# A change to a kernel

A Trainium2 kernel in Tile. Each change is traced through the code before it is run; then its result is given, and at the end why.

## The inputs

From the reference program:

~~~python
D_MODEL = 1024
BATCH = 1
SEQ = 256
DEPTH = 2
D_MIX = D_MODEL
HEAD_DIM = 64
DIFF_HEADS = D_MIX // 256
DIFF_QK_DIM = HEAD_DIM
DIFF_V_DIM = 2 * HEAD_DIM
DSA_HEADS = D_MIX // 256
DSA_DIM = HEAD_DIM
IDX_HEADS = D_MIX // 128
IDX_DIM = HEAD_DIM
FOX_HEADS = D_MIX // 256
FOX_DIM = HEAD_DIM
DIFF_WIDTH = DIFF_HEADS * DIFF_V_DIM
DSA_WIDTH = DSA_HEADS * DSA_DIM
FOX_WIDTH = FOX_HEADS * FOX_DIM
DSA_TOPK_MAX = 256
Q_BLOCK = 128
ROPE_THETA = 10000.0
LN_EPS = 1e-5
SUBLN_EPS = 1e-5
NEG_INF = -1e30
DEEPNORM_ALPHA = (2 * DEPTH) ** 0.25
DEEPNORM_BETA = (8 * DEPTH) ** -0.25
IDX_WEIGHT_SCALE = (IDX_HEADS * IDX_DIM) ** -0.5
VALUE_COLS = ('diff_v', 'dsa_v', 'fox_v')
IN_WIDTH = sum(n for _, n in IN_SPLITS)
CTX_LEN = 256
GRID_W = 64
EPS = 1e-6
D_CONV = 512
CONV_WIDTH = 31
GLA_HEADS = 4
GLA_DK = 64
GLA_DV = 128
GLA_QK = GLA_HEADS * GLA_DK
GLA_V = GLA_HEADS * GLA_DV
GLA_RANK = 16
GLA_GATE_NORM = 16.0
GLA_CHUNK = 64
ATT_HEADS = 8
ATT_KV_HEADS = 2
ATT_HD = 64
def setup_inputs(seed=0):
    out = dict(first_inputs(seed))
    for name, value in second_inputs(seed + 1).items():
        if name != "x":
            out[name + "_2"] = value
    return out
def setup_inputs(seed=0):
    import zlib
    import numpy as np
    out = dict(_drawn_inputs(seed))
    spreads = {}
    factors = {'b_f': 64.0,
     'lam_q1': 4.398,
     'lam_k1': 4.757,
     'lam_q2': 5.287,
     'g_subln': 8.0,
     'norm_g_2': 8.0,
     'b_mod_2': 6.679,
     'b_in_2': 8.0,
     'conv_dw_b_2': 8.0,
     'conv_ln_g_2': 8.0,
     'conv_ln_b_2': 8.0,
     'gla_b_gate_2': 8.0,
     'gla_norm_g_2': 8.0,
     'q_norm_g_2': 8.0,
     'k_norm_g_2': 8.0}
    for name, (base, spread) in spreads.items():
        noise = np.random.default_rng([zlib.crc32(name.encode()), seed]).standard_normal(out[name].shape)
        drawn = base * np.exp(spread * noise) if base else spread * noise
        out[name] = jnp.asarray(drawn.astype(out[name].dtype))
    for name, factor in factors.items():
        out[name] = (out[name] * factor).astype(out[name].dtype)
    return out
~~~

## The kernel

This version passes the check below. Parts that the changes do not touch are left out, as marked.

~~~python
import itertools
import math
from contextlib import ExitStack
import numpy as np
import concourse.bass as bass
import concourse.tile as tile
from concourse import mybir
from concourse._compat import with_exitstack
F32 = mybir.dt.float32
F32R = mybir.dt.float32r
BF = mybir.dt.bfloat16
I32 = mybir.dt.int32
# ... lines 13 to 36 left out
def units1():
# ... lines 38 to 43 left out
    u['F'] = [(f'F{2 * i + m}', 0, 8, [(SPL1[n][0] + 128 * m, 128)])
              for i, n in enumerate(('fox_q', 'fox_k')) for m in range(2)]
# ... lines 46 to 51 left out
def pack(w, units):
    parts = []
    for _, k0, kk, cols in units:
        blk = w.reshape(-1, 128, w.shape[1])[k0:k0 + kk]
        blk = np.concatenate([blk[:, :, a:a + n] for a, n in cols], axis=2)
        parts.append(np.ascontiguousarray(blk.transpose(1, 0, 2)).reshape(-1))
    return np.concatenate(parts)
def unit_table(prefix, units, base):
    t = []
    for key, _, kk, cols in units:
        n = ncols(cols)
        t.append((prefix + key, base, kk, n))
# ... lines 64 to 67 left out
class Ctx:
    pass
class WStream:
    def __init__(self, g, table, looks, f32, fills):
        self.g, self.table = g, table
        self.idx = {t[0]: i for i, t in enumerate(table)}
# ... lines 74 to 79 left out
    def _dma(self):
# ... lines 81 to 84 left out
        t = g.sp.tile([128, kk * n], F32, name=f'wr_{key}', tag='wraw', bufs=g.RAW)
        self.last = self.loads[key] = g.nc.sync.dma_start(t, src[off:off + 128 * kk * n].rearrange("(p n) -> p n", p=128))
# ... lines 87 to 95 left out
        wh = g.sp.tile([128, kk * n], F32R, name=f'wh_{key}', tag='wh', bufs=g.WB)
# ... lines 97 to 144 left out
def split_out(g, hi, lo, src, scale=1.0, scalar_ap=None):
    nc = g.nc
    sc = scalar_ap if scalar_ap is not None else scale
    nc.scalar.activation(hi, src, AF.Copy if scalar_ap is None else AF.Identity, scale=sc)
# ... lines 149 to 153 left out
def block1(g, l, xTh, xTl, xtok, W, last, pre_out=lambda: None, hold=None, each=None):
    nc, sp, pp = g.nc, g.sp, g.pp
# ... lines 156 to 159 left out
    def gemm(key, n, post, nch=4, seq=False):
        ps = [pp.tile([128, 512], F32, name=f'g{l}{key}{tb}', tag='gm', bufs=g.GM) for tb in range(2)]
        def part(tb, js):
            for j in js:
                wh, wl = W.get(f'{l}{key}{j}')
                nk = wh.shape[1]
                for kk in range(nk):
                    k = (KA[j] if key == 'A' else nk * j) + kk
# ... lines 168 to 183 left out
    def transp(src, n, dst, name, scale):
        ps = pp.tile([128, 4, 128], F32, name=name + 'tp', tag='at', bufs=g.AT)
# ... lines 186 to 197 left out
    def post_a(ps, tb):
# ... lines 199 to 203 left out
        pt = pp.tile([128, 3, 128], F32, name=f'at{l}{tb}', tag='at', bufs=g.AT)
# ... lines 205 to 214 left out
    def idx_scores(tb):
        K = 128 * (tb + 1)
# ... lines 217 to 221 left out
        for o in range(0, 8, 2 * hpb):
            two = [pp.tile([128, hpb, K], F32, name=f'is{l}{tb}{o + p}', tag='at', bufs=g.AT) for p in range(2)]
# ... lines 224 to 228 left out
        for hs, ps in banks:
            rl = g.t2([128, hpb, K], f'ir{l}{tb}{hs[0]}')
            nc.scalar.activation(rl, ps, AF.Relu)
            for j, h in enumerate(hs):
                if cur is None:
# ... lines 234 to 255 left out
    def attend(tb, nh, first, score, v_of, width, name, out):
        K = 128 * (tb + 1)
        nk = tb + 1
# ... lines 259 to 261 left out
        banks = [pp.tile([128, n, K], F32, name=f'{name}s{p}', tag='at', bufs=g.AT) for p in range(2)]
# ... lines 263 to 267 left out
        es, eTs = [], []
        for hs, ps in zip(heads, banks):
# ... lines 270 to 272 left out
            for j, h in enumerate(hs):
                last = nc.scalar.activation(e[:, j, :], ps[:, j, :], AF.Exp, bias=nb[:, j:j + 1],
                                            accum_out=sums[:, h:h + 1])
            es.append(e)
        for p in range(2):
            pT = pp.tile([128, n, nk, 128], F32, name=f'{name}t{p}', tag='at', bufs=g.AT)
            for j in range(n):
                for b in range(nk):
                    t = nc.tensor.transpose(pT[:, j, b, :], es[p][:, j, tbs[b]], idf)
                    if last is not None:
                        g.wait(t, last)
                        last = None
            eT = g.tq([128, n, nk, 128], f'{name}T{p}')
            copied = nc.scalar.copy(eT, pT)
            eTs.append(eT)
        po = pp.tile([128, nh, width], F32, name=name + 'po', tag='at', bufs=g.AT)
        for hs, eT in zip(heads, eTs):
            for j, h in enumerate(hs):
                for b in range(nk):
                    for i in range(2):
                        r = slice(64 * i, 64 * i + 64)
                        m = nc.tensor.matmul(po[r, h, :], eT[:, j, b, r], v_of(h, b), start=b == 0, stop=b == nk - 1)
                        if copied is not None:
                            g.wait(m, copied)
                            copied = None
        out(po, sums)
    def mask_causal(ps):
        n, K = ps.shape[1], ps.shape[2]
        nc.tensor.matmul(ps[:, :, K - 128:K], idb, msk[:, None, :].to_broadcast([128, n, 128]), start=True, stop=False,
                         skip_group_check=True)
    def add(ps, a, b):
        nc.tensor.matmul(ps, a, b, start=False, stop=True, skip_group_check=True)
    def dsa(tb, sel):
        def first(ps, hs, K):
            nc.tensor.matmul(ps, idb, sel[:, None, :K].to_broadcast([128, len(hs), K]), start=True, stop=False,
                             skip_group_check=True)
# ... lines 309 to 311 left out
        def out(po, sums):
            rc = sp.tile([128, 4], F32, name=f'drc{l}{tb}', tag='rc', bufs=4)
            nc.vector.reciprocal(rc, sums)
            nc.vector.tensor_mul(mixed[:, tb, 512:768].rearrange("p (h d) -> p h d", d=64), po,
# ... lines 316 to 322 left out
    def scalars():
# ... lines 324 to 330 left out
        nc.scalar.activation(le, ls, AF.Exp)
# ... lines 332 to 337 left out
    def diff(tb, nlam):
        K, nk = 128 * (tb + 1), tb + 1
        po = pp.tile([128, 4, 128], F32, name=f'dfo{l}{tb}', tag='at', bufs=g.AT)
# ... lines 341 to 343 left out
        for h0 in range(0, 4, hpg):
            es, nbs = [], []
            banks = [pp.tile([128, hpg, K], F32, name=f'df{l}{tb}{h0}{m}', tag='at', bufs=g.AT) for m in range(2)]
# ... lines 347 to 352 left out
            for m in range(2):
# ... lines 354 to 356 left out
                for j in range(hpg):
                    nc.scalar.activation(e[:, j, :], ps[:, j, :], AF.Exp, bias=nb[:, j:j + 1],
                                         accum_out=sums[:, h0 + j, m:m + 1])
                es.append(e)
            hsl = slice(h0, h0 + hpg)
            nc.vector.reciprocal(rcs[:, hsl, :], sums[:, hsl, :])
            pT = pp.tile([128, hpg, nk, 128], F32, name=f'dft{l}{tb}{h0}', tag='at', bufs=g.AT)
            for j in range(hpg):
# ... lines 365 to 367 left out
                last = nc.vector.scalar_tensor_tensor(es[0][:, j, :], es[1][:, j, :], c, es[0][:, j, :], op0=OP.mult,
                                                      op1=OP.add)
            for j in range(hpg):
                for b in range(nk):
                    t = nc.tensor.transpose(pT[:, j, b, :], es[0][:, j, tbs[b]], idf)
                    if last is not None:
                        g.wait(t, last)
                        last = None
            eT = g.tq([128, hpg, nk, 128], f'dfT{l}{tb}{h0}')
            nc.scalar.copy(eT, pT)
            for j in range(hpg):
                h = h0 + j
                for b in range(nk):
                    nc.tensor.matmul(po[:, h, :], eT[:, j, b, :], dv[:, b, 128 * h:128 * h + 128], start=b == 0,
                                     stop=b == nk - 1)
        ss = sp.tile([128, 4], F32, name=f'dss{l}{tb}', tag='dss', bufs=2)
        sq = g.t2([128, 128], f'dsq{l}{tb}')
        for h in range(4):
            nc.scalar.activation(sq, po[:, h, :], AF.Square, scale=rcs[:, h, 0:1], accum_out=ss[:, h:h + 1])
# ... lines 387 to 389 left out
        nc.vector.tensor_mul(mixed[:, tb, 0:512].rearrange("p (h d) -> p h d", d=128), po,
                             f[:, :, None].to_broadcast([128, 4, 128]))
    def fox_gates():
# ... lines 393 to 399 left out
        nc.scalar.activation(u, u, AF.Exp)
# ... lines 401 to 411 left out
        ps = pp.tile([4, 256], F32, name=f'fc{l}', tag='at', bufs=g.AT)
# ... lines 413 to 420 left out
    def fox(tb):
# ... lines 422 to 426 left out
        def first(ps, hs, K):
            mask_causal(ps)
            for j, h in enumerate(hs):
# ... lines 430 to 433 left out
        def out(po, sums):
            rc = sp.tile([128, 4], F32, name=f'frc{l}{tb}', tag='rc', bufs=4)
            nc.vector.reciprocal(rc, sums)
            nc.vector.tensor_mul(mixed[:, tb, 768:1024].rearrange("p (h d) -> p h d", d=64), po,
# ... lines 438 to 451 left out
        tg = g.t2([128, 512], f'tg{l}{c}{tb}')
        nc.scalar.activation(tg, ps, AF.Tanh, scale=0.5)
        nc.vector.scalar_tensor_tensor(gates[:, tb, 512 * c:512 * c + 512], tg, 1.0, ps, op0=OP.add, op1=OP.mult)
    def gate(c, tb):
        sg = gates[:, tb, 512 * c:512 * c + 512]
        nc.vector.tensor_mul(sg, sg, mixed[:, tb, 512 * c:512 * c + 512])
        pt = pp.tile([128, 4, 128], F32, name=f'mt{l}{c}{tb}', tag='at', bufs=g.AT)
# ... lines 459 to 474 left out
        I=lambda: gemm('I', 512, lambda ps, tb: silu(1, ps, tb)),
# ... lines 476 to 488 left out
    if last:
# ... lines 490 to 497 left out
    g.after(nc.sync.dma_start(lrow, g.lnrow(l)), W.loads.get(f'{l}O00', W.last))
    lrow = [lrow[:, 0:1024], lrow[:, 1024:2048]]
    s2 = [sp.tile([128, 2], F32, name=f's2{l}{tb}', tag='s2', bufs=2) for tb in range(2)]
    def norm(tb):
        y = mixed[:, tb, :]
        nm = sp.tile([128, 1], F32, name=f'nm{l}{tb}', tag='nm', bufs=2)
# ... lines 504 to 508 left out
        nc.vector.scalar_tensor_tensor(t, y, nm, lrow[0], op0=OP.add, op1=OP.mult)
        r = rsqrt(g, ss, 1, 1.0 / 1024, 1e-5, f'ln{l}{tb}')
        for c in range(2):
            cs = slice(512 * c, 512 * c + 512)
            nc.vector.scalar_tensor_tensor(y[:, cs], t[:, cs], r, lrow[1][:, cs], op0=OP.mult, op1=OP.add)
            if not last:
# ... lines 515 to 525 left out
    def flip(y, tb, c, nm='y'):
        pt = pp.tile([128, 4, 128], F32, name=f'{nm}t{l}{tb}{c}', tag='at', bufs=g.AT)
# ... lines 528 to 552 left out
    if last:
# ... lines 554 to 611 left out
def mod_stream(g, l, W):
    nc, sp, pp = g.nc, g.sp, g.pp
    for s in MORDER:
        ps = pp.tile([128, 256], F32, name=f'mod{l}{s}', tag='gm', bufs=g.GM)
        for k in range(8):
# ... lines 617 to 620 left out
            if k < 7:
                yield
        r = sp.tile([128, 256], F32, name=f'modr{l}{s}', tag='tg', bufs=TG)
        nc.scalar.copy(r, ps)
        pt = pp.tile([128, 2, 4, 2], F32, name=f'modt{l}{s}', tag='at', bufs=g.AT)
# ... lines 626 to 635 left out
        yield
def norm_prep(g, l, seqs, hT, a, n):
    nc, sp, pp = g.nc, g.sp, g.pp
    nm = f'np{l}{seqs[0][1]}{a}'
    nb, ns = n // 128, len(seqs)
    ss = pp.tile([128, ns * nb], F32, name=nm + 'ss', tag='at', bufs=g.AT)
    nk = 512 // n
    for j, (sT, w) in enumerate(seqs):
        pr = g.t2([128, 2, 256], f'{nm}pr{j}')
        for i in range(8 // nk):
            q = g.t2([128, nk, n], f'{nm}q{j}{i}')
            nc.scalar.activation(q, sT[:, nk * i:nk * i + nk, a:a + n], AF.Square)
# ... lines 648 to 653 left out
            if nk == 4:
# ... lines 655 to 661 left out
    rb = pp.tile([128, ns * n], F32, name=nm + 'rb', tag='at', bufs=g.AT)
    for c in range(ns * nb):
        nc.tensor.matmul(rb[:, 128 * c:128 * c + 128], y[:, c:c + 1].to_broadcast([128, 128]), g.idf, start=True, stop=True)
    for j, (sT, w) in enumerate(seqs):
        ts = slice(256 * w + a, 256 * w + a + n)
        for k in range(0, 8, nk):
            x = g.t2([128, nk, n], f'{nm}x{j}{k}')
            for i in range(nk):
# ... lines 670 to 677 left out
def block2(g, l, hT, res_of, W, out=None, then=lambda x: None):
    nc, sp, pp = g.nc, g.sp, g.pp
# ... lines 680 to 688 left out
    tgt = lambda nm: sp.tile([128, NT], F32, name=f'{nm}_{l}', tag='tg', bufs=TG)
    hTh, hTl = hT
    def fm(key, ts=tks):
        wh, wl = W.get(f'{l}{key}')
# ... lines 693 to 714 left out
    def row(nm, n, parts=128):
        t = sp.tile([parts, n], F32, name=f'{nm}_{l}', tag='row', bufs=g.ROW)
        g.after(nc.sync.dma_start(t, g.rowsrc[nm](l)), W.last)
# ... lines 718 to 720 left out
    av2 = av[:, 0:528].rearrange("p (t a d) -> p t a d", t=4, a=2)
    nc.gpsimd.memset(av2[:, :, :, 64:65], 1.0)
    k12 = k8('k12', [128, 2, 2, 512], F32R)
    nc.gpsimd.memset(k12[64:128, 1].bitcast(F32), 0.0)
    nc.vector.tensor_copy(k12[64:72, 1], g.ones[64:72, 0:1, None].to_broadcast([8, 2, 512]))
    lrT = sp.tile([98, 512], F32R, name=f'lrT{l}', tag='lrT', bufs=1)
# ... lines 727 to 749 left out
    def post_k(ps, tb):
# ... lines 751 to 755 left out
        nc.vector.tensor_add(av2[:, tb, :, 0:64], ps[:, 160:288].rearrange("p (a d) -> p a d", a=2),
                             akvb[:, 160:288].rearrange("p (a d) -> p a d", a=2))
        kb = kl[:, 0:128]
        pt = pp.tile([96, 128], F32, name=f'lrt{l}{tb}', tag='at', bufs=g.AT)
# ... lines 760 to 772 left out
        pt = pp.tile([128, 128], F32, name=f'akt{l}{tb}', tag='at', bufs=g.AT)
        nc.tensor.transpose(pt, kb, idf)
        ts = slice(128 * tb, 128 * tb + 128)
        for i in range(2):
            nc.scalar.copy(k12[0:64, :, i, ts], pt[64 * i:64 * i + 64, None, :].to_broadcast([64, 2, 128]))
        nc.scalar.copy(k12[64:128, 0, 1, ts], pt[64:128])
        nc.vector.tensor_sub(k12[64:128, 0, 0, ts], pt[0:64], k12[0:64, 0, 0, ts].bitcast(F32))
        nc.vector.tensor_sub(k12[64:128, 0, 1, ts], pt[64:128], k12[64:128, 0, 1, ts].bitcast(F32))
# ... lines 781 to 787 left out
        if tb < 2:
            gain(qb, 8, 0)
        else:
            rope2(qb, 8, tb - 2, 0, f'q{tb}')
        nc.vector.tensor_mul(qtok[:, tb - TB[0]].rearrange("p (h d) -> p h d", d=64), qb.rearrange("p (h d) -> p h d", d=64),
                             qsl[:, :, None].to_broadcast([128, 8, 64]))
    aoT = k8('aoT', [128, 4, NT])
    if full:
        tm('AKV', 3, (0, 1), 288, post_k)
        tm('AQ', 4, (0, 1), 512, post_q)
        tm('AKV', 3, (2, 3), 288, post_k, seq=full)
        tm('BQ', 4, (2, 3), 512, post_q, seq=full)
    else:
        tm('AQ', 4, (2, 3), 512, post_q)
        tm('AKV', 3, (2, 3), 288, post_k)
        tm('AKV', 3, (0, 1), 288, post_k)
    NS = NT // 256
    upad, ucv = [], []
    for i in range(4):
        pv = fm(f'Va{i}')
        pg = fm(f'Vb{i}')
        up = sp.tile([128, NS, 286], F32, name=f'up{l}{i}', tag='up', bufs=g.UP)
        upad.append(up)
        nc.gpsimd.memset(up[:, :, 0:15], 0.0)
        nc.gpsimd.memset(up[:, :, 271:286], 0.0)
        tg = tgt(f'vt{i}')
        nc.scalar.activation(tg, pg, AF.Tanh, scale=0.5, bias=hb[:, blk('glu', i)])
        mid = up[:, :, 15:271]
        nc.scalar.activation(mid, pv.rearrange("p (s t) -> p s t", t=256), AF.Identity, scale=0.5, bias=hb[:, blk('val', i)])
        nc.vector.scalar_tensor_tensor(mid, tg.rearrange("p (s t) -> p s t", t=256), 1.0, mid, op0=OP.add, op1=OP.mult)
    dw = g.dw[l]
    def conv_taps():
        for i in range(4):
            ucv.append(sp.tile([128, NT], F32, name=f'ucv{l}{i}', tag='up', bufs=g.UP))
            o = ucv[i].rearrange("p (s t) -> p s t", t=256)
            for j in range(31):
                src = upad[i][:, :, j:j + 256]
                if j == 0:
                    yield nc.vector.tensor_scalar(o, src, dw[:, i, 0:1], g.dwb[l][:, i:i + 1], op0=OP.mult, op1=OP.add)
                else:
                    yield nc.vector.scalar_tensor_tensor(o, src, dw[:, i, j:j + 1], o, op0=OP.mult, op1=OP.add)
    taps = conv_taps()
    def some_taps(n, anchor):
        for _ in range(n):
            t = next(taps, None)
            if t is not None:
                g.after(t, anchor)
    def scores(tb, kv):
        nm = f'at{l}{tb}{kv}'
        K = 256 if tb < 2 else 512
        q = qtok[:, tb - TB[0]].rearrange("p (h d) -> p h d", d=64)
        qd = g.t2([128, 4, 2, 64], nm + 'qd')
        nc.scalar.copy(qd, q[:, 4 * kv:4 * kv + 4, None, :].to_broadcast([128, 4, 2, 64]))
        pq = pp.tile([128, 4, 128], F32, name=nm + 'q', tag='at', bufs=g.AT)
        for h in range(4):
            nc.tensor.transpose(pq[:, h, :], qd[:, h].rearrange("p a d -> p (a d)"), idf)
        q1 = g.tq([128, 4, 128], nm + 'q1', F32R)
        q2 = g.tq([128, 4, 128], nm + 'q2', F32R)
        nc.scalar.copy(q1, pq)
        nc.vector.tensor_sub(q2[0:64], pq[0:64], q1[0:64].bitcast(F32))
        nc.gpsimd.memset(q2[64:128].bitcast(F32), 0.0)
        mx = sp.tile([128, 4], F32, name=nm + 'mx', tag='mx', bufs=6)
        yield q1, q2
        n = 512 // K
        for h in range(0, 4, n):
            ps = pp.tile([128, n, K], F32, name=f'{nm}s{h}', tag='at', bufs=g.AT)
            for j in range(n):
                nc.tensor.matmul(ps[:, j, :], q1[:, h + j, :], k12[:, 0, kv, 0:K], start=True, stop=False)
                nc.tensor.matmul(ps[:, j, :], q2[:, h + j, :], k12[:, 1, kv, 0:K], start=False, stop=True)
            nc.vector.tensor_reduce(mx[:, h:h + n], ps, axis=AX.X, op=OP.max)
            if h + n < 4:
                yield
        ms = sp.tile([128, 2, 4], F32R, name=nm + 'ms', tag='nb', bufs=6)
        nc.vector.tensor_scalar(ms[:, 0], mx, -1.0, None, op0=OP.mult)
        nc.vector.scalar_tensor_tensor(ms[:, 1], mx, -1.0, ms[:, 0].bitcast(F32), op0=OP.mult, op1=OP.subtract)
        pm = pp.tile([8, 128], F32, name=nm + 'mt', tag='at', bufs=g.AT)
        nc.tensor.transpose(pm, ms.bitcast(F32).rearrange("p a h -> p (a h)"), idf)
        some_taps(TAPS[l], nc.vector.tensor_mul(q2[64:72], pm[:, None, :].to_broadcast([8, 4, 128]),
                                                g.hm[0:8, :, None].to_broadcast([8, 4, 128])))
        yield
# ... lines 868 to 888 stand in the diff
        nc.vector.tensor_mul(o.rearrange("p (h d) -> p h d", d=64), po[:, :, 0:64], rc.to_broadcast([128, 4, 64]))
        pt = pp.tile([128, 2, 128], F32, name=nm + 'ot', tag='at', bufs=g.AT)
        for i in range(2):
            nc.tensor.transpose(pt[:, i, :], o[:, 128 * i:128 * i + 128], idf)
        c = 128 * tb - T0
        nc.scalar.activation(aoT[:, 2 * kv:2 * kv + 2, c:c + 128], pt, AF.Copy, scale=0.5)
        yield
    prev = iter(())
    for tb, kv in [(tb, kv) for tb in TB for kv in range(2)]:
        nxt = scores(tb, kv)
        qs = next(nxt)
        for st in range(4):
            next(prev, None)
            next(nxt, None)
        prev = weigh(tb, kv, *qs)
    for _ in prev:
        pass
    qkT = k8('qkT', [128, 4, 512])
    for mb in range(2):
        ps = fm(f'GK{mb}', ts=slice(0, 512))
        nc.scalar.activation(qkT[:, 2 + mb, :], ps, AF.Identity, bias=b_all[:, blk('gk', mb)])
    for mb in range(2):
        ps = fm(f'GQ{mb}')
        nc.scalar.activation(qkT[:, mb, tks], ps, AF.Identity, scale=0.125, bias=g.bq8[l][:, mb:mb + 1])
    gv = k8('gv', [128, 4, 512])
    for t in ((0, 1), (2, 3)):
        tm('GV', 4, t, 512, lambda ps, tb: nc.vector.tensor_add(gv[:, tb, :], ps, gvb), seq=t[0] == 0)
    st2 = g.t2([128, 2, 2, 128], f'sts{l}')
    sts = [st2[:, d] for d in range(2)]
    w3 = g.tq([98, 512], f'w3{l}', F32R)
    nc.scalar.copy(w3, wup)
    nc.vector.scalar_tensor_tensor(w3[64:98], wup[64:98], g.zc[64:98, 0:1], w3[64:98].bitcast(F32), op0=OP.mult,
                                   op1=OP.subtract)
    def gla(part):
        need_o = full or part == 1
        tsl = slice(256 * part, 256 * part + 256)
        gw = k8(f'gw{part}', [128, 2048]) if part else gw0
        of = gw[:, 0:1024].rearrange("p (t h e) -> p t h e", t=2, h=4)
        qs, kis, befores = [], [], []
        la = [t2(f'la{part}{tb}') for tb in range(2)]
        me, zs = [t2(f'me{part}{tb}') for tb in range(2)], []
        for tb in range(2):
            z = pp.tile([128, 512], F32, name=f'z{l}{part}{tb}', tag='at', bufs=g.AT)
            c = 256 * part + 128 * tb
            nc.tensor.matmul(z, lrT[:, c:c + 128], w3, start=True, stop=True)
            nc.scalar.activation(me[tb], z, AF.Abs)
            zs.append(z)
            ex = nc.scalar.activation(me[tb], me[tb], AF.Exp, scale=-1.0)
        for tb in range(2):
            ln = nc.scalar.activation(me[tb], me[tb], AF.Ln, bias=1.0)
            g.after(ln, ex)
            nc.vector.scalar_tensor_tensor(la[tb], zs[tb], 0.0, me[tb], op0=OP.min, op1=OP.subtract)
        for d in range(2):
            nm = f'gl{l}{part}{d}'
            cum = pp.tile([128, 2, 256], F32, name=nm + 'cum', tag='at', bufs=g.AT)
            for pr in range(2):
                for tb in range(2):
                    c0 = 256 * d + 128 * pr
                    nc.tensor.matmul(cum[:, pr, 128 * tb:128 * tb + 128], la[tb][:, c0:c0 + 128], g.gmask[:, d, :],
                                     start=True, stop=True)
            last = sp.tile([128, 2, 4], F32, name=nm + 'last', tag='glast', bufs=2)
            cum4 = cum.rearrange("p r (c t) -> p r c t", t=64)
            nc.vector.tensor_copy(last, cum4[:, :, :, 0 if d else 63])
            dec = sp.tile([128, 2, 4], F32, name=nm + 'dec', tag='gdec', bufs=2)
            nc.scalar.activation(dec, last, AF.Exp, scale=1.0 / 16)
            r3 = lambda t: t.rearrange("p (r t) -> p r t", r=2)
            ks = t2(nm + 'ks')
            nc.vector.tensor_sub(ks.rearrange("p (r c t) -> p r c t", r=2, c=4),
                                 last[:, :, :, None].to_broadcast([128, 2, 4, 64]), cum4)
            nc.scalar.activation(ks, ks, AF.Exp, scale=1.0 / 16)
            nc.vector.tensor_mul(r3(ks), r3(ks), qkT[:, 2:4, tsl])
            if need_o:
                qi, ki = r3(t2(nm + 'qi')), r3(t2(nm + 'ki'))
                nc.scalar.activation(qi, cum, AF.Exp, scale=1.0 / 16)
                nc.scalar.activation(ki, cum, AF.Exp, scale=-1.0 / 16)
                nc.vector.tensor_mul(qi, qi, qkT[:, 0:2, tsl])
                nc.vector.tensor_mul(ki, ki, qkT[:, 2:4, tsl])
            pt = pp.tile([128, 2, 2, 128], F32, name=nm + 'ktp', tag='at', bufs=g.AT)
            for tb in range(2):
                for pr in range(2):
# ... lines 969 to 971 left out
            pc = [pp.tile([128, 2, 2, 128], F32, name=f'{nm}c{par}', tag='at', bufs=g.AT) for par in range(2)]
# ... lines 973 to 982 left out
            for i, c in enumerate(order):
# ... lines 984 to 987 left out
                if before[i] is None:
# ... lines 989 to 993 left out
            befores.append([before[order.index(c)] for c in range(4)])
            if need_o:
                qs.append(qi)
                kis.append(ki)
        if not need_o:
            return
        nm = f'gl{l}{part}'
        am = []
        pas = [pp.tile([128, 2, 4, 64], F32, name=f'{nm}a{hf}', tag='at', bufs=g.AT) for hf in range(2)]
# ... lines 1003 to 1012 left out
        for hf in range(2):
            pa = pas[hf]
            a, b = [t2(f'{nm}am{hf}{d}').rearrange("p (a c t) -> p a c t", a=4, c=2) for d in range(2)]
            for d, t in enumerate((a, b)):
# ... lines 1017 to 1019 left out
            am.append(a.rearrange("p a c t -> p a (c t)"))
        pos = [pp.tile([128, 2, 2, 128], F32, name=f'{nm}o{hf}', tag='at', bufs=g.AT) for hf in range(2)]
        for hf in range(2):
            for i in range(4):
                tb, pr = divmod(i, 2)
                h = 2 * pr + hf
                nc.tensor.matmul(pos[hf][:, tb, pr, :], am[hf][:, 2 * tb + pr, :],
                                 gv[:, 2 * part + tb, 128 * h:128 * h + 128], start=i == 0, stop=True,
                                 skip_group_check=True)
        for d in range(2):
            for tb in range(2):
                for pr in range(2):
                    for cp in range(2):
                        c = 2 * tb + cp
                        S0 = befores[d][c]
                        for hf in range(2 if S0 is not None else 0):
                            r = slice(64 * hf, 64 * hf + 64)
                            nc.tensor.matmul(pos[hf][64 * cp:64 * cp + 64, tb, pr, :], qs[d][r, pr, 64 * c:64 * c + 64],
                                             S0[r, pr, :], start=False, stop=True, skip_group_check=True)
        for hf in range(2):
            nc.scalar.copy(of.rearrange("p t (r f) e -> p t r f e", f=2)[:, :, :, hf, :], pos[hf])
        nm = f'gn{l}{part}'
# ... lines 1042 to 1046 left out
        for tb in range(2):
            nc.vector.tensor_mul(of[:, tb], of[:, tb], y[:, 4 * tb:4 * tb + 4, None].to_broadcast([128, 4, 128]))
            pt = pp.tile([128, 4, 128], F32, name=f'{nm}t{tb}', tag='at', bufs=g.AT)
# ... lines 1050 to 1055 left out
        tg = tgt(f'gt{n}{f}')
        nc.scalar.activation(tg, ps, AF.Tanh, scale=0.5, bias=hb[:, blk(n, f)])
# ... lines 1058 to 1064 left out
        tg = tgt(f'gt{n}{f}')
        nc.scalar.activation(tg, ps, AF.Tanh, scale=0.5, bias=hb[:, blk(n, f)])
        nc.vector.scalar_tensor_tensor(tg, tg, 1.0, src, op0=OP.add, op1=OP.mult)
# ... lines 1068 to 1074 left out
    def merge_gate(n, f, sg=None):
        pm = fm(f'{n}_{f}')
        if sg is None:
# ... lines 1078 to 1080 left out
    def merge(bi, o, i, sg, y, ntaps):
        wh, wl = W.get(f'{l}{o}{i}')
        for mb in range(2):
# ... lines 1084 to 1089 left out
            if bi == 0:
                last = nc.vector.scalar_tensor_tensor(a, sg[mb], 1.0, py[:, :NT], op0=OP.add, op1=OP.mult)
            else:
                nc.vector.scalar_tensor_tensor(sg[mb], sg[mb], 1.0, py[:, :NT], op0=OP.add, op1=OP.mult)
                last = nc.vector.tensor_add(a, a, sg[mb])
            some_taps(ntaps, last)
# ... lines 1096 to 1104 left out
    def conv_finish():
        for _ in taps:
            pass
        ns = []
        for tb in range(NT // 128):
            pt = pp.tile([128, 4, 128], F32, name=f'cvt{l}{tb}', tag='at', bufs=g.AT)
# ... lines 1111 to 1119 left out
            ns.append(n)
        for f in range(4):
            pt = pp.tile([128, NT], F32, name=f'cvb{l}{f}', tag='at', bufs=g.AT)
# ... lines 1123 to 1178 left out
    def residual(key, r, w, c0):
        for f in range(8):
# ... lines 1181 to 1187 left out
            if out is not None and f % 2:
# ... lines 1189 to 1216 left out
    same = (i[:, None] // 64) == (i[None, :] // 64)
# ... lines 1218 to 1237 left out
def par2(inp):
# ... lines 1239 to 1246 left out
    out.append(np.stack([fm(inp['c_ctx_2']), fm(inp['c_2'][0])], axis=2).reshape(128, 16))
# ... lines 1248 to 1264 left out
def host_arrays(inp):
    h = dict(xt=xT_layout(inp['x'][0]), xtok=inp['x'][0], ctxt=xT_layout(inp['ctx_2'][0]), cst=consts(CST),
             par1=par1(inp), par2=par2(inp), rowp=rowpar(inp), wup=wup(inp))
    for i, lst in enumerate(CST1):
# ... lines 1269 to 1281 left out
    for nm, w in lst:
# ... lines 1283 to 1287 left out
def setup(ctx, tc, ins):
# ... lines 1289 to 1292 left out
    g.pp = ctx.enter_context(tc.tile_pool(name="psum", bufs=4, space=PSUM))
    sp = g.sp = ctx.enter_context(tc.tile_pool(name="act", bufs=1))
    g.GM, g.AT, g.RAW, g.WB, g.ROW, g.K8, g.T2, g.UP, g.TE, g.TQ = KN
    g.k8 = lambda shape, name, dt=F32: sp.tile(shape, dt, name=name, tag='k8', bufs=g.K8)
    g.te = lambda shape, name, dt=F32: sp.tile(shape, dt, name=name, tag='te', bufs=g.TE)
# ... lines 1298 to 1302 left out
    g.wait = lambda a, b: tc.add_manual_dep(a.ins, b.ins.name, sync, reason="both in one go")
    g.after = lambda a, b: tc.add_manual_dep(a.ins, b.ins.name, nosync, reason="one engine, this order")
# ... lines 1305 to 1315 left out
    def load(nm, lst, more=0):
        c = g.sp.tile([128, width(lst) + more], F32, name=nm, tag='up', bufs=g.UP)
# ... lines 1318 to 1339 left out
def setup_mod(g, ins, W):
# ... lines 1341 to 1343 left out
    if W.loads:
        g.after(d, W.last)
# ... lines 1346 to 1361 left out
def setup2(g, ins):
# ... lines 1363 to 1369 left out
    for l in L:
# ... lines 1371 to 1374 left out
        g.hbin.append(scaled(g.bin[l], 0.5, 'hbin'))
        g.bq8.append(scaled(g.bin[l][:, BLK['gq']:BLK['gq'] + 2], 0.125, 'bq8'))
        g.hclg.append(scaled(g.clg[l], 0.5, 'hclg'))
        g.hclb.append(scaled(g.clb[l], 0.5, 'hclb'))
        g.ggn.append(scaled(v[f'ggn{l}'], 0.5, 'hggn'))
        g.rope2.append(None)
    g.rowsrc = {}
    rp = ins['rowp']
    for i, (n, o, w) in enumerate((('gvb', 0, 512), ('aqb', 512, 512), ('akvb', 1024, 288))):
# ... lines 1384 to 1409 left out
def load_xtok(g, ins, W):
    xtok = g.k8([128, 2, 1024], 'xtok0')
    g.after(g.nc.sync.dma_start(xtok, ins['xtok'].rearrange("(t p) d -> p t d", p=128)), W.last)
# ... lines 1413 to 1418 left out
    for w, nm, kk in (('wc', 'oc', 4), ('wg', 'og', 4), ('wa', 'oa', 4), ('wo', 'o', 8)):
# ... lines 1420 to 1422 left out
def program(ctx, tc, ins, out, parts=(1, 2)):
# ... lines 1424 to 1433 left out
    for l in range(2):
        t2 = tables2(ins, l)
        o = [t2[f'{l}{k}'] for k in order2(l)]
        if l == 0:
            o = o[:7] + [(f'0BQ{i}', *e[1:]) for i, e in enumerate(o[3:7])] + o[7:]
            o += [(f'0p{i}', *e[1:]) for i, e in enumerate(o[-8:])]
# ... lines 1440 to 1451 left out
    def loaded(src, nm, key=None):
        t = g.k8([128, 8, 256], nm)
        d = nc.sync.dma_start(t, src.rearrange("p (k t) -> p k t", k=8))
        if key is not None:
            g.after(d, W.loads.get(key, W.last))
# ... lines 1457 to 1518 left out
~~~

## The check

Each version is built for the chip and then run in the instruction-level simulator with its race detector on. The run must end, and the outputs must be finite and agree with the reference within bounds. A version can fail by a data race, a semaphore race, a deadlock, NaN or inf, wrong values, a read of memory that it has not written, or a refusal by the build. The simulator fills memory that was never written with NaN and refuses most reads of bytes that still belong to an earlier tile. Tile gives a tile its slot at its first write; tiles of one tag take their slots in the order in which the code first writes them, while other ready work may be reordered; a deadlock over slots is found when the kernel is built.

## Change 1, to the kernel above

~~~diff
--- before.py
+++ after.py
@@ -868,21 +868,28 @@
     def weigh(tb, kv, q1, q2):
         nm = f'at{l}{tb}{kv}'
         nk = 2 if tb < 2 else 4
-        po = pp.tile([128, 4, 66], F32, name=nm + 'po', tag='at', bufs=g.AT)
+        es = []
         for b in range(nk):
             bs = slice(128 * b, 128 * b + 128)
             pe = pp.tile([128, 4, 128], F32, name=f'{nm}e{b}', tag='at', bufs=g.AT)
             nc.tensor.matmul(pe, k12[:, 0, kv, bs], q1, start=True, stop=False)
-            nc.tensor.matmul(pe, k12[:, 1, kv, bs], q2, start=False, stop=True)
+            mm = nc.tensor.matmul(pe, k12[:, 1, kv, bs], q2, start=False, stop=True)
             e = g.te([128, 4, 128], f'{nm}x{b}')
-            nc.scalar.activation(e, pe, AF.Exp)
+            last = nc.scalar.activation(e, pe, AF.Exp)
+            es.append(e)
+            if b < nk - 1:
+                yield
+        po = pp.tile([128, 4, 66], F32, name=nm + 'po', tag='at', bufs=g.AT)
+        for b, e in enumerate(es):
             for h in range(4):
                 for i in range(2):
                     r = slice(64 * i, 64 * i + 64)
-                    nc.tensor.matmul(po[r, h, 0:65], e[:, h, r], av2[:, b, kv, 0:65], start=b == 0 and h == 0,
-                                     stop=b == nk - 1, skip_group_check=True)
-            if b < nk - 1:
-                yield
+                    m = nc.tensor.matmul(po[r, h, 0:65], e[:, h, r], av2[:, b, kv, 0:65], start=b == 0 and h == 0,
+                                         stop=b == nk - 1, skip_group_check=True)
+                    if last is not None:
+                        g.after(m, mm)
+                        pass
+                        last = None
         rc = sp.tile([128, 4, 1], F32, name=nm + 'rc', tag='rc', bufs=4)
         nc.vector.reciprocal(rc, po[:, :, 64:65])
         o = t2(nm + 'o', 256)
~~~

### Trace

1. Hunks, in the diff's order.
   - `es = []` replaces the early `po = pp.tile([128, 4, 66] ...)`; the `pp.tile` call moves below the `b` loop (tag `at`, PSUM).
   - The second score matmul is bound to `mm`, the Exp activation to `last`, and `es.append(e)` keeps every `e` (tag `te`, SBUF, `g.TE` slots).
   - The `yield` under `if b < nk - 1` now follows the activation, with no value matmuls before it.
   - A second loop over `enumerate(es)` holds the value matmuls, bound to `m`.
   - `g.after(m, mm)` is added on the first value matmul, then `pass`, then `last = None`.

2. Generator protocol. For `tb` < 2, `nk = 2`: the first `next` runs b=0 and yields; the second runs b=1, skips the yield, does eight matmuls per b, the reciprocal, the product, the transposes and the copy into `aoT`, then takes the final yield. For `nk = 4`, yields come after b=0, 1, 2, and the fourth `next` runs b=3 and the tail. The old form had `nk - 1` yields plus the last one as well. The driver gives four `next(prev, None)` per pair and finishes with `for _ in prev`, so every generator is exhausted.

3. Names. `e` and `b` are rebound by the second loop. Inside it `b` is 0..nk-1 again, so `av2[:, b, kv, 0:65]` and `start=b == 0 and h == 0` pair block b with `es[b]`. The tail uses `nm`, `po`, `rc`, `o`, `kv`, `tb`; none was overwritten. `last` and `mm` are locals of `weigh`, bound on the last trip: b=1 or b=3. Each trip takes a fresh `g.te` tile, so `es` holds distinct tiles.

4. Is `po` accumulated correctly? One partition of `po` is 4·66·4 = 1056 bytes, within one 2 KiB bank. The output is `po[r, h, 0:65]` with r = 0..63 or 64..127. At b=0, h=0, i=0 the start flag clears the bits of the bank on quadrants 0 and 1; at i=1, on quadrants 2 and 3. The Trainium skill, page "PSUM — Partial Sum Buffer", gives the zero region as the whole bank on the quadrants written, and a matmul without the flag overwrites where the bit is clear.
   - b=0, h=1..3: columns 66h..66h+64 have clear bits, so they are overwritten.
   - b=1, h=0..3: bits set, so they add. Middle and last trips also add.
   - No start flag comes after another head's first write on the same quadrants: for i=1 the start is the second matmul of all, touching other quadrants.
   The sums over b are therefore those of softmax numerator and denominator (column 64 is the ones column). The result is the same as in the old interleaving.

5. Is each `e` complete when PE reads it? The old text may be read as needing an explicit wait, and the branch has only `g.after`, which is a `nosync` edge between two instructions of one engine. The data edge is separate: `nc.scalar.activation(e, pe, AF.Exp)` writes the tile `e`, and the matmul reads `e[:, h, r]` of the same tile. Tile traces that read-after-write and generates the cross-engine semaphore wait for each of `es[0]` to `es[nk-1]`. The missing explicit wait takes no such edge away. The `pass` is inert.

6. Is `g.after(m, mm)` legal? `m` and `mm` are both on TensorE, and `mm` stands earlier in the code. The edge asks PE to issue b=0's value product after the last block's score product. No completion is inferred from it: `m` writes `po`, `mm` writes the last `pe`, and `m` reads nothing that `mm` writes. The skill's TensorE page says matmuls start and complete in program order in any case. No wait or increment hangs on this edge.

7. Slots of `te`: can holding four `e` tiles close a cycle? `g.TE` comes from `KN`, whose values are left out. The question is taken for each value.
   - TE ≥ 4: all four are written with no reuse inside one generator.
   - TE = 3: x3 needs x0's slot. x0 is released after its eight value matmuls. The first of those needs x0 (done), `po`'s slot and `mm` of block 3. `mm` writes `pe` of block 3 and reads `k12` and `q2`; it does not need x3. So e3's PSUM product, then po's b=0 matmuls, then x3. No cycle.
   - TE = 2: x2 needs x0 released. `mm` of block 3 still needs only a PSUM slot. Then b=0 matmuls free x0, x2 is written, b=1 matmuls free x1, x3 is written, then b=2 and b=3. No cycle.
   Had the edge been a wait on `last`, x3 would be required before b=0, which would close a cycle for TE < 4; it is on `mm`, so that does not arise.
   - TE = 1: x1 needs x0 released, and blocks 1 to 3 pile up in PSUM; handled with the next step.

8. Slots of `at`. For `nk = 4` the first writes run, interleaved with the next pair's scores: pq, e0, s0, e1, s1, e2, s2, e3, po, ot, s3, mt. Each s tile is freed by its `tensor_reduce`, independent of `weigh`. Each e tile is freed by its Exp. With TE ≥ 4 only one or two e tiles are live when `po` is first written. With TE = 2, e2 and e3 remain while `po` is taken: three slots. With TE = 1, e1, e2, e3 and po: four slots. `g.AT` is left out too, so a total cannot be formed. Printed uses of the tag are dense (`two` banks in idx_scores, `pc` pairs plus others in `gla`), but no exact value follows. In the old form `po` occupied a bank from b=0 onward; with enough `te` slots the new form asks less of `at`. At the first pair `prev` is empty, and at the last pair no scores run; both are lighter.

9. Other tags. `q1`, `q2` (`tq`) are last read by block nk-1's score products, which already lay in the last `next`; their lifetime does not lengthen. `k12` and `av2` are written before the driver starts, and `av2[:, b]` for b up to 3 is filled by `post_k` in both branches. `rc`, `o` and `ot` stay after the value products. No SBUF tile is added in size or count, so space does not grow.

10. Engine and PSUM hazards. Value products write `po`'s bank, the Exps read `pe`'s banks; two live tiles never share a bank. The reciprocal and product on VectorE read `po` only after its last matmul by the data edges. Both halves of `po` use the full 128-row contraction, so there are no different row tiles writing one bank. Operands, dtypes and shapes of the matmuls are those of the removed lines.

11. Weighing. No data edge is lost, sums and flags come out equal, and the ordering edge is acyclic. The riskiest access is the first read of `es[0]` after all score products, with x2 or x3 possibly queued for its slot; it is closed by `g.after(m, mm)` naming a product that does not need the last `e`. The residue is the unprinted pair `g.TE`, `g.AT`, where a very small pool could lock at build. The forecast is a pass.

Verdict before the run: it passes the check (chance of passing: 84 in 100).

### Result

The version passed the check.

## Why change 1 passed

A near version deadlocked:

~~~text
DeadlockException: Deadlock detected!
Tile lrT1_8689 (needed by I-8690, InstTensorCopy from kernel.py::727) is waiting for a slot of tag 'lrT' of pool 'act' (bufs=1); all of that tag's slots are held by lrT0_3760.
Tile at020x2_5041 (needed by I-5042, InstActivation from kernel.py::878) is waiting for a slot of tag 'te' of pool 'act' (bufs=2); all of that tag's slots are held by at020x0_5023, at020x1_5032.
Tile mtm31_0_5928 (needed by I-5929, InstActivation from kernel.py::1086) is waiting for a slot of tag 'tg' of pool 'act' (bufs=2); all of that tag's slots are held by modr10_5782, mtm30_0_5895.
[cut]
~~~

From that version to this one:

~~~diff
--- before.py
+++ after.py
@@ -889,5 +889,5 @@
                     if last is not None:
                         g.after(m, mm)
-                        g.wait(m, last)
+                        pass
                         last = None
         rc = sp.tile([128, 4, 1], F32, name=nm + 'rc', tag='rc', bufs=4)
~~~

The easiest place to break is the `te` tag. With `tb` 2 there are four blocks, but the message prints `bufs=2`, held by `at020x0_5023` and `at020x1_5032`, while `at020x2_5041` waits. `es.append(e)` now keeps every `e` until the value loop, so x2 can be written only after the b=0 value matmuls have released x0.

In the near version `g.wait(m, last)` made the first value matmul wait for the last Exp, the one that writes x3. That Exp cannot precede x2, which needs x0's slot, which needs the matmul that waits. This closes a cycle. The ring follows from the code and the printed slots; the `lrT` and `tg` lines of the message are likely only consequences.

This version has `pass` there. What remains, `g.after(m, mm)`, names the fourth block's score product, which writes PSUM tile `pe` and needs no `te` slot. So the b=0 matmuls run, free x0, let x2 be written, and so on. The reads of each `e` stay ordered, since Tile traces the activation's write and the matmul's read itself. The rule is Tile's: a slot returns only after all accessors of its tile, so no first reader may wait on a write that needs the slot. `start=b == 0 and h == 0` keeps the sums equal.

On a chip. No chip run of this version is shown, and a pass in the simulator leaves that open.

The trace in hindsight. The forecast was right. Step 7 decided it: its TE = 2 case is the real one, and its remark that a wait on `last` closes a cycle for TE < 4 is what the near version's message shows. One false step: step 2, "so every generator is exhausted". With `nk = 4`, `weigh` has four yields and, unless it belongs to the last pair, four `next` calls leave it suspended at the last yield; nothing follows that yield, so no work is lost. Steps 7 and 8 rested on the left-out `g.TE` and `g.AT`. The message settles `te` at two slots; the pass settles that `at` suffices at its built size, though its count is still not printed.

To carry over. When a loop is split so that tiles of one tag are all written before their readers run, check whether any added edge makes the first reader wait for a write beyond the tag's slot count. An edge to an instruction that needs no slot of that tag, and does not itself wait on a write that needs one, does not close this ring.
